# A change to a kernel

A Trainium2 kernel in raw Bass. Each change is traced through the code before it is run; then its result is given, and at the end why.

## The inputs

From the reference program:

~~~python
D_MODEL = 1024
BATCH = 1
SEQ = 256
DEPTH = 1
CONV_DIM = D_MODEL
CONV_KERNEL = 31
SSM_EXPAND = 2
SSM_DIM = SSM_EXPAND * D_MODEL
SSM_HEAD_DIM = 64
SSM_HEADS = SSM_DIM // SSM_HEAD_DIM
SSM_GROUPS = 4
SSM_STATE = 128
SSM_CONV = 4
SSM_CHUNK = 128
SSM_BC = 2 * SSM_GROUPS * SSM_STATE
FFN_DIM = 2816
FFN_CONV = 3
DN_ALPHA = (2 * DEPTH) ** 0.25
DN_BETA = (8 * DEPTH) ** -0.25
LN_EPS = 1e-5
RMS_EPS = 1e-5
IN_SIZES = (2 * CONV_DIM, SSM_DIM, SSM_DIM + SSM_BC, SSM_HEADS, D_MODEL, D_MODEL)
IN_DIM = sum(IN_SIZES)
MOBA_HEADS = 8
MOBA_HEAD_DIM = 64
MOBA_BLOCK = 256
MOBA_TOPK = 3
MOBA_Q_CHUNK = 64
DIFF_HEADS = 4
DIFF_HEAD_DIM = 64
ATTN_Q_BLOCK = 128
ROPE_THETA = 10000.0
N_GROUPS = 4
EXPERTS_PER_GROUP = 8
N_EXPERTS = N_GROUPS * EXPERTS_PER_GROUP
EXPERT_TOPK = 2
D_EXPERT = 512
NORM_EPS = 1e-6
NEG_INF = -1e30
MOBA_WIDTH = MOBA_HEADS * MOBA_HEAD_DIM
DIFF_QK_WIDTH = DIFF_HEADS * 2 * DIFF_HEAD_DIM
DIFF_V_WIDTH = DIFF_HEADS * 2 * DIFF_HEAD_DIM
def setup_inputs(seed=0):
    out = dict(first_inputs(seed))
    for name, value in second_inputs(seed + 1).items():
        if name != "x":
            out[name + "_2"] = value
    return out
def setup_inputs(seed=0):
    import zlib
    import numpy as np
    out = dict(_drawn_inputs(seed))
    spreads = {}
    factors = {'conv_dw_b': 6.866,
     'conv_ln_g': 5.606,
     'conv_ln_b': 8.0,
     'ssm_conv_b': 8.0,
     'ssm_d': 8.0,
     'ssm_norm_w': 3.841,
     'ffn_dw_b': 6.535,
     'b_ada_2': 2.769,
     'norm1_g_2': 8.0,
     'lambda_q1_2': 6.506,
     'lambda_k1_2': 5.391,
     'lambda_k2_2': 5.193,
     'diff_subln_g_2': 8.0,
     'norm2_g_2': 4.307,
     'b_group_2': 6.414,
     'b_expert_2': 8.0,
     'final_g_2': 2.947}
    for name, (base, spread) in spreads.items():
        noise = np.random.default_rng([zlib.crc32(name.encode()), seed]).standard_normal(out[name].shape)
        drawn = base * np.exp(spread * noise) if base else spread * noise
        out[name] = jnp.asarray(drawn.astype(out[name].dtype))
    for name, factor in factors.items():
        out[name] = (out[name] * factor).astype(out[name].dtype)
    return out
~~~

## The kernel

This version passes the check below. Parts that the changes do not touch are left out, as marked.

~~~python
from contextlib import ExitStack
import concourse.bass as bass
from concourse import mybir
P = 128
F32 = mybir.dt.float32
I32 = mybir.dt.int32
BF16 = mybir.dt.bfloat16
ALU = mybir.AluOpType
ACT = mybir.ActivationFunctionType
AX_X = mybir.AxisListType.X
ds = bass.ds
T = 256
TT = T // P
D = 1024
KD = D // P
# ... lines 16 to 26 left out
E_ = 32
EG = 4
EP = E_ // EG
DE = 512
CAP = 64
# ... lines 32 to 56 left out
def tile_order():
    def some(name, a, b):
# ... lines 59 to 71 left out
SLOT = 4096
def tiles_of(name):
    return [n for (k, _), n in TILE.items() if k == name]
def U0(name):
    return UNIT[name][0]
def program(nc, x, params, consts, final_rows, c_rows, w_in, w_conv_out, w_ssm_out, w_o, w_up, w_down, w_ada, w_in2, w_pm, w_pd, w_out2,
            w_route, w_gate_e, w_up_e, w_down_e, out):
    with ExitStack() as ctx:
        def sb(name, n, dt=F32):
            return ctx.enter_context(nc.sbuf_tensor(name, [P, n], dt))
        def sem(name):
            return ctx.enter_context(nc.semaphore(name))
        def v3(ap, b):
            return ap.rearrange("p (a b) -> p a b", b=b)
        par_t, con_t = sb("par", NPAR), sb("con", NCON)
        def par(name, a=0, n=None):
            o, w = PAR[name]
            return par_t[:, o + a:o + a + (w - a if n is None else n)]
        def con(name):
            o, w = CON[name]
            return con_t[:, o:o + w]
        def par_at(name, j):
# ... lines 94 to 101 stand in the diff
        wroute = sb("wroute", KD * (EG + E_))
        hT_t, resid_t, sc1_t, sc2_t = sb("hT", KD * T), sb("resid", KD * T), sb("scratch1", KD * T), sb("scratch2", KD * T)
        hT, resid, scr1, scr2 = v3(hT_t[:], T), v3(resid_t[:], T), v3(sc1_t[:], T), v3(sc2_t[:], T)
        region = sb("region", KF * T)
        stat = sb("stat", 4 * T)
        small = sb("small", 448)
# ... lines 108 to 111 left out
        x_tok = carve(arena, TT * D)
        conv_t = x_tok
        glu_v = carve(arena, KD * (T + CK - 1))
        xbc_t = carve(arena, KX * T)
        z_t = carve(arena, KS * T)
        ga_t = carve(arena, KS * T)
        yz_t = carve(arena, KS * T)
        assert at[0] <= 6 * SLOT
        x_tok, conv_o, glu_v, xbcT, zs, gates, yz = (v3(x_tok, D), v3(conv_t, T), v3(glu_v, T + CK - 1), v3(xbc_t, T),
# ... lines 121 to 160 left out
        first_down = region[:, 0:SLOT]
# ... lines 162 to 207 left out
        r_el, r_hot1, r_hot2 = (rcarve(TT * E_, E_) for _ in range(3))
        r_top, r_tmp, r_m1, r_m2, r_e2, r_gs, r_w1, r_w2 = (rcarve(TT) for _ in range(8))
        cnt_f, cnt_i = sb("cnt_f", 1), sb("cnt_i", 1, I32)
        bank = [ctx.enter_context(nc.psum_tensor(f"bank{b}", [P, 512], F32)) for b in range(8)]
        g2_bank = [bank[TILE["out2", t] % NB] for t in (0, 3)]
        spread_bank = [bank[6], bank[7], bank[4], bank[5]]
        sems = {}
        def sem_(name):
            if name not in sems:
                sems[name] = sem(name)
            return sems[name]
# ... lines 219 to 226 stand in the diff
        final_in, out_written = sem("final_in"), sem("out_written")
        class Own:
            def __init__(self, eng, sm):
                self.eng, self.sm, self.n = eng, sm, 0
            def do(self, ins):
# ... lines 232 to 244 left out
        def wait_read(eng, n, turn=0):
            eng.wait_ge(tile_read[n % NB], n // NB + 2 + turn)
# ... lines 247 to 249 left out
        def wait_tile(eng, name, t, turn=0):
            eng.wait_ge(tile_done, TILE[name, t] + 1 + NB * turn)
            return bank[TILE[name, t] % NB]
        def norm_count(p, h=0):
            return {"cn": 1, "n1": 2 + h, "n2": 4, "r1": 5}[p]
        TOK = (slice(0, P), slice(P, T))
        def read_sem(name, t):
            return tile_read[TILE[name, t] % NB]
        def arrived(n):
            names = [k for m in range(n % 2, n + 1, 2) for k, (u, c) in UNIT.items() if u <= m < u + c]
            return sum(32 if k in HALVES else 16 for k in names)
# ... lines 261 to 266 left out
        wada = w_ada.rearrange("(m p) d -> p m d", p=P)
        wge = w_gate_e.rearrange("e (p k) n -> p e (k n)", p=P)
        wue = w_up_e.rearrange("e (p k) n -> p e (k n)", p=P)
        wde = w_down_e.rearrange("e (p k) n -> p e (k n)", p=P)
        wup2 = w_up.rearrange("(p k) (h n) -> p k h n", p=P, h=2)
# ... lines 272 to 278 stand in the diff
                if b + 1 < NPASS:
                    further_passes(eng, n_max, do_pass, b + 1)
                    eng.sem_inc(sem_("passes_done"), 1)
        block = ctx.enter_context(nc.Block())
        @block.sync
        def _(sp):
            for c in range(TT):
                sp.dma_start(x_tok[:, c, :], x[c * P:(c + 1) * P, :]).then_inc(x_in[c], 16)
            def last_use(n):
                name = [k for k, (u, c) in UNIT.items() if u <= n < u + c][0]
                u, units, tiles = n - U0(name), UNIT[name][1], len(tiles_of(name))
                if name == "down":
                    return (tile_done, TILE[name, u // 2] + 1) if u % 2 else (sem_("down_unit"), u // 2 + 1)
                return tile_done, TILE[name, (u + 1) * tiles // units - 1] + 1
            def load(name, u, shape, src, turn=0):
                n = U0(name) + u
# ... lines 295 to 301 left out
                if n == 0:
                    for h, arrival in enumerate((sem_("first_rows"), dense_in[0])):
                        sp.dma_start(shape(dense[0])[:, h * KD // 2:(h + 1) * KD // 2, :],
                                     src[:, h * KD // 2:(h + 1) * KD // 2, :]).then_inc(arrival, 16)
                elif name in HALVES:
                    for h in range(2):
                        sp.dma_start(shape(dense[n % 2])[:, :, h, :], src[:, :, h, :]).then_inc(dense_in[n % 2], 16)
                else:
                    sp.dma_start(shape(dense[n % 2]), src).then_inc(dense_in[n % 2], 16)
# ... lines 311 to 319 left out
            def halves(t):
                return t[:].rearrange("p (k h n) -> p k h n", k=KD, h=2)
# ... lines 322 to 328 left out
            def load_ada(i, turn=0):
                if i >= 2:
                    sp.wait_ge(sem_("ada_summed"), turn * 8 + 4 * (i - 1))
                sp.dma_start(v3(expert[4 + i % 2], D), wada[:, ds(turn * 8 + i * 4, 4), :]
                             ).then_inc(sem_(f"ada_in{i % 2}"), 16)
            def up(u, i=0):
                load("up", u, halves, wup2[:, :, :, ds(i * 512 + u * 256, 256)], i)
            up(0)
            up(1)
# ... lines 338 to 341 left out
            with sp.Fori(0, 4) as i:
                for u in (2, 3):
                    up(u, i)
                    load_ada(u, i)
            up(10)
            for u in range(8):
                load("down", u, lambda t: v3(t[:, 0:KF * P], P), wdn[:, :, u * P:(u + 1) * P])
                if u < 2:
                    load_ada(10 + u)
# ... lines 351 to 468 stand in the diff
            for c, half, ready, n in ((0, 0, "out_ready", 1), (0, 1, "rows_std", 1 + 3), (1, 1, "out_ready", 3),
                                      (1, 0, "rows_std", 1 + 4)):
                sp.wait_ge(sem_(ready), n)
                sp.dma_start(out[c * P:(c + 1) * P, half * 512:(half + 1) * 512],
                             out_t[:, c, half * 512:(half + 1) * 512]).then_inc(out_written, 16)
            sp.wait_ge(out_written, 64)
        @block.gpsimd
        def _(pool):
# ... lines 477 to 507 left out
            def ffn_product(t, turn=0):
                pool.wait_ge(sem_("silu_gate"), t + 1 + 4 * turn)
# ... lines 510 to 517 left out
            def gain_rows(b):
                added = 4 + 4 * NPAIR * (b + 1)
                for n, (c, half) in enumerate(((0, 0), (1, 0), (0, 1))):
                    part = slice(half * 512, (half + 1) * 512)
# ... lines 522 to 524 left out
            pool.wait_ge(sem_("counted"), 1)
            n_max = pool.value_load(cnt_i[0:1, 0:1], min_val=0, max_val=T)
# ... lines 527 to 530 left out
        def _(pe):
            mm, tr = nc.tensor.matmul, nc.tensor.transpose
            def open_tile(name, t, turn=0):
                n = TILE[name, t]
                pe.wait_ge(tile_read[n % NB], n // NB + 1 + turn)
                return bank[n % NB]
            def have(name, u, turn=0):
                n = U0(name) + u
                pe.wait_ge(dense_in[n % 2], arrived(n) + turn * (32 if name in HALVES else 16))
# ... lines 540 to 718 left out
                    b = v3((bank[TILE["up", j] % NB] if h else open_tile("up", j))[:], T)
# ... lines 720 to 749 left out
                b = v3(open_tile("down", t)[:], T)
# ... lines 751 to 815 left out
            for a in range(16):
# ... lines 817 to 821 left out
                def some(k0, k1):
# ... lines 823 to 845 left out
                tile("out2", t, 0, KD, lambda k, m: w[:, k, (2 * (t % 2) + m) * P:(2 * (t % 2) + m + 1) * P], gates2, ready,
                     **more)
# ... lines 848 to 857 left out
            def route_pair(t):
                wait_read(pe, TILE["out2", t])
# ... lines 860 to 867 left out
            out2_tile(3, half=sem_("first_half"), between=lambda: route_pair(2), second=out2_bank[1][:, T:2 * T])
# ... lines 869 to 871 left out
            wait_read(pe, TILE["out2", 3])
# ... lines 873 to 889 left out
            def gather(r, v, chunks, parts=True):
                if chunks[0] == 0:
                    pe.wait_ge(sem_("sel_ready"), v + 1)
                    if parts:
                        pe.wait_ge(sem_("x_rest"), 4)
                which = [(x, sel_b) for x in row_part] if parts else [(r_tok, sel)]
                for m in chunks:
                    for c in range(TT):
                        for n, (x, s) in enumerate(which):
                            last = mm(bank[m // 4][:, (m % 4) * 2 * CAP:(m % 4 + 1) * 2 * CAP],
                                      x[:, c, m * P:(m + 1) * P], s[:, r, c * 2 * CAP:(c + 1) * 2 * CAP],
                                      start=(c, n) == (0, 0), stop=(c, n) == (TT - 1, len(which) - 1))
                last.then_inc(sem_("gathered"), 1)
            def turn_selection(r, v):
                pe.wait_ge(sem_("sel_ready"), v + 1)
                pe.wait_ge(sem_("weights_ready"), v + 1)
                pe.wait_ge(sem_("y_added"), v * 4 + 1)
                for c in range(TT):
                    slots = sel_b[:, r, c * 2 * CAP:(c + 1) * 2 * CAP]
                    mm(bank[6][:, c * P:(c + 1) * P], slots, ident_b[:], start=True, stop=True)
                for c in range(TT):
                    slots = sel_b[:, r, c * 2 * CAP:(c + 1) * 2 * CAP]
                    last = mm(bank[6][:, T:T + 6], slots, w_pair[:, r, c * 6:(c + 1) * 6], start=c == 0, stop=c == 1)
                last.then_inc(sem_("selT_done"), 1)
            def both(dst, tokens, w, k_n, done, ready=None, marks=(), some=None):
                for k in range(k_n) if some is None else some:
                    if k in marks:
                        last.then_inc(sem_("first_half"), 1)
                    if ready is not None:
                        ready(k)
                    for e in range(2):
                        last = mm(dst[e * CAP:(e + 1) * CAP, :], tokens(k, e), w[e][:, k, :], start=k == 0,
                                  stop=k == k_n - 1)
# ... lines 923 to 978 stand in the diff
                    columns(1, "down_used")
            def spread(r, v, last=False):
                pe.wait_ge(sem_("selT_ready"), v + 1)
                for half in range(2):
                    part = slice(half * 512, (half + 1) * 512)
                    pe.wait_ge(sem_("oute_ready"), v * 2 + (1 + half))
                    if last:
                        for c in range(TT):
                            mm(spread_bank[2 * half + c][:], selT_whole[:, c * P:(c + 1) * P], out_num[:, part], start=True,
                               stop=True).then_inc(sem_("spread_done"), 1)
                        continue
                    numbers = (upper_half(out_num[:, part]), upper_half(out_rest[:, part]), out_last[:, part])
                    for n, x in enumerate(numbers):
                        for c in range(TT):
# ... lines 993 to 1030 stand in the diff
            own = Own(act, act_step)
            act.dma_start(con_t[:, 0:P], consts[:, 0:P]).then_inc(sem_("ln_in"), 16)
            act.dma_start(par_t[:, 0:16], params[:, 0:16]).then_inc(sem_("ln_in"), 16)
            def norm(p, src, ready, b=None, func=ACT.Identity, dst=None, after=None):
                if ready is not None:
# ... lines 1036 to 1040 left out
                if b is not None:
                    for k in range(KD):
                        act.wait_ge(sem_("norm_scaled"), KD * norm_count(p) - KD + k + 1)
                        f(dst[:, k, :], dst[:, k, :], func, bias=b(k)).then_inc(sem_(p + "_out"), 1)
                        if after is not None:
# ... lines 1046 to 1141 left out
            for h in range(2):
                tok = TOK[h]
                for q in range(2):
                    part = slice(4 * q, 4 * q + 4)
                    act.wait_ge(sem_("norm_centred"), 4 + 2 * h + q + 1)
                    f(scr2[:, part, tok], scr1[:, part, tok], ACT.Square).then_inc(sem_("n1_sq"), 1)
                act.wait_ge(sem_("norm_var"), norm_count("n1", h))
                f(stat[:, T:2 * T][:, tok], stat[:, 0:T][:, tok], ACT.Sqrt).then_inc(sem_("norm_std"), 1)
                for k in range(KD):
                    act.wait_ge(sem_("norm_scaled"), KD * norm_count("n1", h) - KD + k + 1)
# ... lines 1152 to 1156 left out
            def silu_gate(t, turn=0):
                act.wait_ge(sem_("ffn_conv"), t + 1 + 4 * turn)
                if t >= 2:
                    act.wait_ge(sem_("act_ready"), t - 1 + 4 * turn)
# ... lines 1161 to 1172 left out
            def next_square(k0, k1):
                act.wait_ge(sem_("norm_scaled"), KD * norm_count("n2") - KD + k1)
                f(scr2[:, k0:k1, :], resid[:, k0:k1, :], ACT.Square).then_inc(sem_("r1_sq"), 1)
# ... lines 1176 to 1198 left out
            for t in range(8):
                b = wait_tile(act, "qk", t)
                for to in range(0, P, 32):
                    part, other = slice(to, to + 32), slice(to ^ 32, (to ^ 32) + 32)
# ... lines 1203 to 1243 left out
            pieces = (slice(0, 512), slice(512, 768), slice(768, 1024))
# ... lines 1245 to 1249 left out
            def copy_rows(c, q):
                rows = bank[4 + 2 * c + min(q, 1)][:, (0, 0, 256)[q]:(512, 256, 512)[q]]
                f(r_tok[:, c, pieces[q]], rows, ACT.Copy).then_inc(sem_("rows_read"), 1)
# ... lines 1253 to 1268 left out
            for half in range(2):
                act.wait_ge(sem_("g2_done"), half + 1)
                f(g2_row[:, half * 512:(half + 1) * 512], g2_bank[half][:], ACT.Copy
                  ).then_inc(sem_("g2_read"), 1)
# ... lines 1273 to 1283 left out
            def silu_gates(v):
                act.wait_ge(sem_("gate_used"), v + 1)
# ... lines 1286 to 1289 left out
            def pair(r, v, more=True, between=None):
                silu_gates(v)
                if between is not None:
                    between()
                read_selT(r, v, last=not more)
                read_hidT(v)
                if more:
                    read_gathered(1 - r, v + 1)
# ... lines 1298 to 1305 left out
            def moe_pass(b):
                v = b * NPAIR
                read_gathered(0, v)
                pair(0, v)
                if b == 0:
                    act.wait_ge(sem_("counted"), 1)
                    n_max = act.value_load(cnt_i[0:1, 0:1], min_val=0, max_val=T)
                    act.wait_ge(sem_("rows_read"), 6)
                    act.wait_ge(sem_("down_used"), 1)
                    scale_rows()
                pair(1, v + 1, between=second_parts if b == 0 else None)
                with act.Fori(0, NPAIR // 2 - 2) as i:
                    pair(0, i * 2 + (v + 2))
                    pair(1, i * 2 + (v + 3))
                pair(0, v + NPAIR - 2)
                pair(1, v + NPAIR - 1, more=False)
                f(mx[:, 1:2], ones[:, 0:1], ACT.Sqrt)
                added = 4 + 4 * NPAIR * (b + 1)
                def square(n, c, half, total):
                    part = slice(half * 512, (half + 1) * 512)
                    act.wait_ge(sem_("y_added"), added - 3 + n)
                    f(x_rows[:, c, part], r_tok[:, c, part], ACT.Square, accum_out=ssum[:, total:total + 1]
                      ).then_inc(sem_("squared"), 1)
                    act.wait_ge(sem_("squared"), 5 + 4 * b + n + 1)
                square(0, 0, 0, 0)
                square(1, 1, 0, 1)
                square(2, 0, 1, 2)
                act.wait_ge(sem_("rows_var"), 1 + 3 * b + 1)
                f(out_scale[:, 0:1], ssum[:, 2:3], ACT.Sqrt, scale=1.0 / D, bias=half_var[:, 0:1]).then_inc(sem_("rows_std"), 1)
                square(3, 1, 1, 3)
                act.wait_ge(sem_("rows_var"), 1 + 3 * b + 2)
                f(out_scale[:, 1:2], ssum[:, 3:4], ACT.Sqrt, scale=1.0 / D, bias=half_var[:, 1:2]).then_inc(sem_("rows_std"), 1)
                act.wait_ge(sem_("rows_var"), 1 + 3 * b + 3)
                act.wait_ge(sem_("act_ready"), KF + 3 * b + 3)
                f(out_t[:, 0, 512:1024], out_t[:, 0, 512:1024], ACT.Copy, scale=out_scale[:, 0:1]).then_inc(sem_("rows_std"), 1)
                act.wait_ge(sem_("out_ready"), 3 * b + 2)
                f(out_t[:, 1, 0:512], out_t[:, 1, 0:512], ACT.Copy, scale=out_scale[:, 1:2]).then_inc(sem_("rows_std"), 1)
                return n_max if b == 0 else None
            n_max = moe_pass(0)
            further_passes(act, n_max, moe_pass)
        @block.vector
        def _(dve):
# ... lines 1348 to 1353 left out
            def norm(p, src, dst, g, eps, centre=True, filler=lambda: None):
# ... lines 1355 to 1366 left out
                ts(stat[:, 0:T], bank[7][:, 0:T], 1.0 / D, eps, ALU.mult, ALU.add).then_inc(sem_("norm_var"), 1)
# ... lines 1368 to 1540 left out
            def open_gate(name, t, first):
                b = wait_tile(dve, name, t)
                part = gates[:, first + 2 * t:first + 2 * t + 2, :]
                stt(part, part, 1.0, v3(b[:], T), ALU.add, ALU.mult).then_inc(read_sem(name, t), 1)
# ... lines 1545 to 1555 left out
            wait_all_read(dve, "gate")
# ... lines 1557 to 1578 left out
            for h in range(2):
# ... lines 1580 to 1587 left out
                for q in range(2):
                    part = slice(4 * q, 4 * q + 4)
# ... lines 1590 to 1595 left out
                ts(stat[:, 0:T][:, tok], bank[7][:, tok], 1.0 / D, LN_EPS, ALU.mult, ALU.add).then_inc(sem_("norm_var"), 1)
# ... lines 1597 to 1601 left out
            def ffn_conv(t, turn=0):
                b = wait_tile(dve, "up", t, turn)
                if t >= 2:
                    dve.wait_ge(sem_("act_ready"), t - 1 + 4 * turn)
# ... lines 1606 to 1616 left out
                dve.sem_inc(read_sem("up", t), 1)
                dve.sem_inc(sem_("ffn_conv"), 1)
            def ada_sum(i, turn=0):
                dve.wait_ge(sem_(f"ada_in{i % 2}"), turn * 16 + (i // 2 + 1) * 16)
                w = v3(expert[4 + i % 2], D)
                for m in range(4):
                    stt(w[:, m, :], w[:, m, :], 1.0, c_act, ALU.mult, ALU.mult,
                        accum_out=mod[:, ds(turn * 8 + (4 * i + m), 1)]).then_inc(sem_("ada_summed"), 1)
            dve.wait_ge(sem_("norm_scaled"), KD * norm_count("n1", 1))
# ... lines 1626 to 1653 left out
            for t in range(3):
                b = wait_tile(dve, "down", t)
                tt(resid[:, 2 * t:2 * t + 2, :], v3(b[:], T), resid[:, 2 * t:2 * t + 2, :],
                   ALU.add).then_inc(read_sem("down", t), 1)
                wait_read(dve, TILE["down", t])
# ... lines 1659 to 1662 left out
            wait_tile(dve, "down", 3)
            tt(resid[:, 7, :], bank[6][:, 0:T], resid[:, 7, :], ALU.add).then_inc(sem_("n2_part"), 1)
            dve.wait_ge(sem_("n2_part"), 3)
            dve.sem_inc(read_sem("down", 3), 1)
# ... lines 1667 to 1674 left out
            ts(var, bank[7][:, 0:T], 1.0 / D, LN_EPS, ALU.mult, ALU.add).then_inc(sem_("norm_var"), 1)
# ... lines 1676 to 1683 left out
            stt(var, bank[7][:, 0:T], 1.0 / D, eps_var, ALU.mult, ALU.add).then_inc(sem_("norm_var"), 1)
# ... lines 1685 to 1790 left out
            for t in range(3):
                b = wait_tile(dve, "out2", t)
                do(add_branch(2 * t, b[:, 0:T]))
                add_branch(2 * t + 1, b[:, T:2 * T]).then_inc(read_sem("out2", t), 1)
            dve.wait_ge(sem_("first_half"), 1)
            add_branch(6, bank[TILE["out2", 3] % NB][:, 0:T]).then_inc(sem_("lg_bias"), 1)
            wait_tile(dve, "out2", 3)
            add_branch(7, bank[TILE["out2", 1] % NB][:, T:2 * T]).then_inc(read_sem("out2", 3), 1)
# ... lines 1799 to 1805 left out
            ts(rsum[:, 0:2], rsum[:, 0:2], 1.0 / D, NORM_EPS, ALU.mult, ALU.add).then_inc(sem_("rows_var"), 1)
# ... lines 1807 to 1816 left out
                do(tt(hot, con("place")[:, 0:n].unsqueeze(1).to_broadcast([P, TT, n]), per_tile(tmp, n), keep))
# ... lines 1818 to 1855 left out
            def select(own, r, pair, v, first=False):
                if not first:
                    dve.wait_ge(sem_("selT_done"), v - 1)
                places = [((c * 2 + e) * CAP, pair * 2 + (c * E_ + e)) for c in range(TT) for e in range(2)]
                if first:
                    at_slot = sel[:, r, :].rearrange("p (c e s) -> p c e s", c=TT, e=2)
                    slot = con("slot").unsqueeze(1).unsqueeze(1).to_broadcast([P, TT, 2, CAP])
                    place = v3(rank[:], E_)[:, :, 2 * r:2 * r + 2].unsqueeze(3).to_broadcast([P, TT, 2, CAP])
# ... lines 1864 to 1869 left out
                for n, (o, col) in enumerate(places):
                    ins = ts(sel_b[:, r, o:o + CAP], con("slot"), rank[:, ds(col, 1)], None, ALU.is_equal)
                    own.do(ins) if n < 3 or (first and r == 0) else ins.then_inc(sem_("sel_ready"), 1)
                V.tensor_copy(v3(w_pair[:, r, :], 6), w_part[:, :, ds(pair * 6, 6)]).then_inc(sem_("weights_ready"), 1)
            def add_spread(v, some=range(4)):
                for q in some:
                    dve.wait_ge(sem_("spread_done"), v * 4 + (q + 1))
                    dve.wait_ge(sem_("y_added"), v * 4 + (q + 1))
                    part = r_tok[:, q % 2, (q // 2) * 512:(q // 2 + 1) * 512]
                    tt(part, part, spread_bank[q][:], ALU.add).then_inc(sem_("y_added"), 1)
            def hidden(v):
                dve.wait_ge(sem_("gate_silu"), v + 1)
                dve.wait_ge(sem_("up_used"), v + 1)
# ... lines 1883 to 1888 left out
            def read_out(own, r, v, last=False):
                for half, done in enumerate(("down_half", "down_used")):
                    part = slice(half * 512, (half + 1) * 512)
                    dve.wait_ge(sem_(done), v + 1)
# ... lines 1893 to 1915 left out
            def finish_rows(own, b, v):
                add_spread(v, (0, 1, 2))
                dve.wait_ge(sem_("squared"), 5 + 4 * b + 1)
                ts(half_var[:, 0:1], ssum[:, 0:1], 1.0 / D, NORM_EPS, ALU.mult, ALU.add).then_inc(sem_("rows_var"), 1)
                add_spread(v, (3,))
                dve.wait_ge(sem_("squared"), 5 + 4 * b + 2)
                ts(half_var[:, 1:2], ssum[:, 1:2], 1.0 / D, NORM_EPS, ALU.mult, ALU.add).then_inc(sem_("rows_var"), 1)
                dve.wait_ge(final_in, 16)
                dve.wait_ge(sem_("y_added"), 4 + 4 * NPAIR * (b + 1))
# ... lines 1925 to 1934 left out
            def moe_pass(b, own):
                for r in range(2):
                    select(own, r, r, b * NPAIR + r, first=b == 0)
                    if b == 0 and r == 0:
                        own.do(V.tensor_reduce(cnt_f[:], bank[4][:, 2 * E_:3 * E_], AX_X, ALU.max))
                        V.tensor_copy(cnt_i[:], cnt_f[:]).then_inc(sem_("counted"), 1)
                if b == 0:
                    dve.wait_ge(sem_("g2_read"), 2)
                v = b * NPAIR
                pair_step(own, 0, 0, v, spread_last=False)
                if b == 0:
                    dve.wait_ge(sem_("counted"), 1)
                    n_max = dve.value_load(cnt_i[0:1, 0:1], min_val=0, max_val=T)
                    split_rows(own)
                pair_step(own, 1, 1, v + 1)
                turns = NPAIR // 2 - 2
                with dve.Fori(0, turns) as i:
                    own.turns(i, 18, turns)
                    pair_step(own, 0, i * 2 + 2, i * 2 + (v + 2))
                    pair_step(own, 1, i * 2 + 3, i * 2 + (v + 3))
                own.end()
                pair_step(own, 0, NPAIR - 2, v + NPAIR - 2, more=False)
                pair_step(own, 1, NPAIR - 1, v + NPAIR - 1, more=False, last=True)
                finish_rows(own, b, v + NPAIR - 1)
                return n_max if b == 0 else None
            n_max = moe_pass(0, own)
            again = Own(dve, sem_("dve_more_step"))
            def more(b):
# ... lines 1963 to 1967 left out
def kernel(**inputs):
# ... lines 1969 to 2005 left out
    tables = {
# ... lines 2007 to 2011 left out
        "place": np.broadcast_to(E_ - np.arange(E_, dtype=f32), (P, E_)),
        "seg_pick": ((i % H)[:, None] == np.arange(H)[None, :]).astype(f32),
    }
    consts = np.ascontiguousarray(np.concatenate([tables[n] for n, _ in CONSTS], axis=1).astype(f32))
    arrays = {"params": params, "consts": consts, "final_g": np.ascontiguousarray(every(in_order(a["final_g_2"]))),
              "c_rows": np.ascontiguousarray(every(a["c_2"])), "x": in_order(a["x"][0])}
    for n in IN[1:]:
        if n == "w_route":
            arrays[n] = np.concatenate([a["w_group_2"][0], a["w_expert_2"][0]], axis=1)
        elif n == "w_ada_2":
            arrays[n] = np.ascontiguousarray(in_order(np.reshape(a[n][0], (D, 6, D))).reshape(D, -1).T)
        elif n in ("w_o", "w_ffn_down", "w_out_2", "w_gate_2", "w_up_2", "w_down_2"):
# ... lines 2024 to 2030 stand in the diff
    r = run_bass_kernel_spmd(nc, [{f"in_{n}": np.ascontiguousarray(v) for n, v in arrays.items()}], core_ids=[0])
    return r.results[0]["out"].reshape(T, KD, P).transpose(0, 2, 1).reshape(1, T, D)
~~~

## The check

Each version is built for the chip and then run in the instruction-level simulator with its race detector on. The run must end, and the outputs must be finite and agree with the reference within bounds. A version can fail by a data race, a semaphore race, a deadlock, NaN or inf, wrong values, a read of memory that it has not written, or a refusal by the build. The simulator fills memory that was never written with NaN and refuses most reads of bytes that still belong to an earlier tile.

## Change 1, to the kernel above

~~~diff
--- before.py
+++ after.py
@@ -94,8 +94,10 @@
             return par_t[:, ds(j + PAR[name][0], 1)]
         ident, upper, before, ones = (con(n) for n in ("ident", "upper", "before", "ones"))
         dense = [sb(f"dense{s}", SLOT) for s in range(2)]
-        arena = sb("arena", 6 * SLOT)
-        expert = [arena[:, s * SLOT:(s + 1) * SLOT] for s in range(6)]
+        arena = sb("arena", 7 * SLOT)
+        expert = [arena[:, s * SLOT:(s + 1) * SLOT] for s in range(7)]
+        last_dense = U0("out2") % 2
+        ring = expert[0:4] + [expert[6], expert[4], dense[last_dense][:], dense[1 - last_dense][:], expert[5]]
         gate_slot = [[expert[0], expert[1]], [dense[0][:], dense[1][:]]]
         up_slot, down_slot = [expert[2], expert[3]], [expert[4], expert[5]]
         wdt = sb("wdt", KD * H)
@@ -219,8 +221,7 @@
         params_in, consts_in, wdt_in, wroute_in = (sem(n) for n in ("params_in", "consts_in", "wdt_in", "wroute_in"))
         x_in = [sem(f"x_in{c}") for c in range(TT)]
         dense_in = [sem(f"dense_in{s}") for s in range(2)]
-        gate_in = [[sem(f"gate_in{r}_{e}") for e in range(2)] for r in range(2)]
-        up_in, down_in = ([sem(f"{n}_in{e}") for e in range(2)] for n in ("up", "down"))
+        gate_in, up_in, down_in = ([sem(f"{n}_in{r}") for r in range(2)] for n in ("gate", "up", "down"))
         tile_done = sem("tile_done")
         tile_read = [sem(f"tile_read{b}") for b in range(NB)]
         act_step, dve_step = sem("act_step"), sem("dve_step")
@@ -272,7 +273,25 @@
         wglu2 = w_in[:, 0:2 * D].rearrange("(p k) (h n) -> p k h n", p=P, h=2)
         NPAIR = E_ // 2
         NPASS = T // CAP
-        EARLY = 6
+        KIND = ("gate", "up", "down")
+        AHEAD = len(ring)
+        PIECES = (4, 4, 4, 4, 2, 2, 2, 2, 2, 2, 2)
+        def place_of(kind, e, pair):
+            i = 6 * pair + 2 * KIND.index(kind) + e
+            return i - (i > 4)
+        def matrix_at(place):
+            i = place + (place >= 4)
+            return KIND[i % 6 // 2], i % 2, i // 6
+        def slot_of(kind, e, pair):
+            return first_down if (kind, e, pair) == ("down", 0, 0) else ring[place_of(kind, e, pair) % AHEAD]
+        def arrivals(kind, e, pair):
+            if (kind, e, pair) == ("down", 0, 0):
+                return 1
+            place = place_of(kind, e, pair) - AHEAD
+            return PIECES[place] if 0 <= place < len(PIECES) else 1
+        def arrived_pair(kind, pair, b=0, turn=0):
+            n = sum(arrivals(kind, e, p) for e in range(2) for p in range(pair % 2, (pair if b == 0 else NPAIR - 1) + 1, 2))
+            return 16 * n + (32 * ((b - 1) * NPAIR // 2 + pair // 2 + 1 + turn) if b else 0)
         def further_passes(eng, n_max, do_pass, b=1):
             with eng.If(n_max > b * CAP):
                 do_pass(b)
@@ -351,118 +370,107 @@
             def load_expert(slot, arrival, w, e, pair):
                 src = w[:, ds(pair * 2 + e, 1), :].rearrange("p e n -> p (e n)")
                 sp.dma_start(slot, src).then_inc(arrival, 16)
-            def load_gates(r, pair):
-                for e in range(2):
-                    load_expert(gate_slot[r][e], gate_in[r][e], wge, e, pair)
-            def load_ups(pair):
-                for e in range(2):
-                    load_expert(up_slot[e], up_in[e], wue, e, pair)
-            def load_downs(pair):
-                for e in range(2):
-                    load_expert(down_slot[e], down_in[e], wde, e, pair)
-            def load_last_downs():
-                def piece(e, k0, k1, n0, n1, arrival):
-                    sp.dma_start(v3(down_slot[e], D)[:, k0:k1, n0:n1],
-                                 v3(wde[:, E_ - 2 + e, :], D)[:, k0:k1, n0:n1]).then_inc(arrival, 16)
-                for e in range(2):
-                    piece(e, 0, 2, 0, D, down_in[e])
-                for half in range(2):
-                    for e in range(2):
-                        piece(e, 2, 4, half * 512, (half + 1) * 512, sem_(f"last_down{half}"))
-            load_gates(0, 0)
+            inputs, arrival = dict(zip(KIND, (wge, wue, wde))), dict(zip(KIND, (gate_in, up_in, down_in)))
+            def load_matrix(kind, e, pair):
+                load_expert(slot_of(kind, e, pair), arrival[kind][pair % 2], inputs[kind], e, pair)
+            for e in range(2):
+                load_matrix("gate", e, 0)
             sp.wait_ge(sem_("ada_summed"), 48)
-            load_ups(0)
+            for e in range(2):
+                load_matrix("up", e, 0)
             for u, c in enumerate((0, 512, 1536, 2048)):
                 load("qk", u, flat, wi2[:, :, c:c + 512])
             for u, c in enumerate((1024, 2560)):
                 load("v", u, flat, wi2[:, :, c:c + 512])
             stage("gate2", 4, flat, lambda u: wi2[:, :, ds(u * 512 + 3072, 512)])
+            load_matrix("down", 1, 0)
             load("proj_m", 0, lambda t: v3(t[:], D), wpm)
             load("proj_d", 0, lambda t: v3(t[:], D), wpd)
             sp.wait_ge(sem_("ossq_done"), 1)
-            load_expert(first_down, down_in[0], wde, 0, 0)
+            load_matrix("down", 0, 0)
             stage("out2", 2, flat, lambda u: wo2[:, :, ds(u * 512, 512)])
-            sp.wait_ge(down_in[0], 16)
-            load_expert(down_slot[0], down_in[0], wde, 0, 1)
-            first = U0("out2") % 2
+            load_matrix("gate", 0, 1)
             sp.wait_ge(tile_done, TILE["out2", 1] + 1)
-            load_expert(gate_slot[1][first], gate_in[1][first], wge, first, 1)
+            load_matrix("gate", 1, 1)
             sp.wait_ge(tile_done, TILE["out2", 3] + 1)
-            load_expert(down_slot[1], down_in[1], wde, 1, 0)
-            load_expert(gate_slot[1][1 - first], gate_in[1][1 - first], wge, 1 - first, 1)
+            load_matrix("up", 0, 1)
+            load_matrix("up", 1, 1)
             sp.wait_ge(sem_("masked"), 16)
             sp.dma_start(final_g, final_rows).then_inc(final_in, 16)
-            def refill(r, pair, v):
-                sp.wait_ge(sem_("gate_used"), v)
-                load_gates(r, pair + 1)
-                sp.wait_ge(sem_("up_used"), v)
-                load_ups(pair)
-                sp.wait_ge(sem_("down_used"), v)
-                load_downs(pair)
-            def refill_by_pieces(pair):
-                told = 2 if pair == 1 else 9
-                def pieces(slots, arrival, w, of, n, used):
-                    nonlocal told
-                    for q in range(n):
-                        if q == n - 1:
-                            sp.wait_ge(sem_(used), pair)
-                        else:
-                            sp.wait_ge(sem_("first_half"), told)
-                            told = told + 1
-                        part = slice(q * SLOT // n, (q + 1) * SLOT // n)
-                        for e in (0, 1) if len(slots) == 2 else (1,):
-                            sp.dma_start(slots[e][:, part] if len(slots) == 2 else slots[0][:, part], w[:, 2 * of + e, part]
-                                         ).then_inc(arrival[e], 16)
-                r = (pair + 1) % 2
-                pieces(gate_slot[r], gate_in[r], wge, pair + 1, 4 if pair == 1 else 2, "gate_used")
-                pieces(up_slot, up_in, wue, pair, 4 if pair == 1 else 2, "up_used")
-                pieces(down_slot if pair == 2 else down_slot[1:], down_in, wde, pair, 2, "down_used")
-            def refill_in_turn(r, pair, v):
-                sp.wait_ge(sem_("up_used"), v)
-                load_ups(pair)
-                sp.wait_ge(sem_("down_used"), v)
-                load_downs(pair)
-                sp.wait_ge(sem_("gate_used"), v)
-                load_gates(r, pair + 1)
-            def halves(slots, w, pair, first_half, arrival):
+            def piece(place, q, n):
+                kind, e, pair = matrix_at(place)
+                part = slice(q * SLOT // n, (q + 1) * SLOT // n)
+                sp.dma_start(slot_of(kind, e, pair)[:, part], inputs[kind][:, 2 * pair + e, part]
+                             ).then_inc(arrival[kind][pair % 2], 16)
+            def pieces(places, n, marks, used, pair):
+                for q in range(n):
+                    if q < n - 1:
+                        sp.wait_ge(sem_("first_half"), marks + q)
+                    else:
+                        sp.wait_ge(sem_(used), pair + 1)
+                    for place in places:
+                        piece(place, q, n)
+            pieces((AHEAD, AHEAD + 1), 4, 2, "gate_used", 0)
+            pieces((AHEAD + 2, AHEAD + 3), 4, 5, "up_used", 0)
+            pieces((AHEAD + 4,), 2, 8, "down_used", 0)
+            pieces((AHEAD + 5, AHEAD + 6), 2, 9, "gate_used", 1)
+            pieces((AHEAD + 7, AHEAD + 8), 2, 10, "up_used", 1)
+            pieces((AHEAD + 9, AHEAD + 10), 2, 11, "down_used", 1)
+            def halves_of(places, first):
+                for half in range(2):
+                    for place in places:
+                        kind, e, pair = matrix_at(place)
+                        part = slice(half * SLOT // 2, (half + 1) * SLOT // 2)
+                        sp.dma_start(slot_of(kind, e, pair)[:, part], inputs[kind][:, 2 * pair + e, part]
+                                     ).then_inc(arrival[kind][pair % 2] if half else sem_(first), 16)
+            def last_downs():
+                def part(e, k0, k1, n0, n1, told):
+                    sp.dma_start(v3(slot_of("down", e, NPAIR - 1), D)[:, k0:k1, n0:n1],
+                                 v3(wde[:, E_ - 2 + e, :], D)[:, k0:k1, n0:n1]).then_inc(told, 16)
+                for e in range(2):
+                    part(e, 0, 2, 0, D, arrival["down"][1])
                 for half in range(2):
                     for e in range(2):
-                        part = slice(half * SLOT // 2, (half + 1) * SLOT // 2)
-                        sp.dma_start(slots[e][:, part], w[:, 2 * pair + e, part]
-                                     ).then_inc(arrival[e] if half else sem_(first_half), 16)
-            def last_refills(v):
-                sp.wait_ge(sem_("up_used"), v)
-                halves(up_slot, wue, NPAIR - 2, "late_up", up_in)
-                sp.wait_ge(sem_("down_used"), v)
-                load_downs(NPAIR - 2)
-                sp.wait_ge(sem_("gate_used"), v)
-                halves(gate_slot[1], wge, NPAIR - 1, "late_gate", gate_in[1])
-                sp.wait_ge(sem_("up_used"), v + 1)
-                halves(up_slot, wue, NPAIR - 1, "late_up", up_in)
-                sp.wait_ge(sem_("down_used"), v + 1)
-                load_last_downs()
-            def rest(v):
-                first = 0
-                if v == 0:
-                    refill_by_pieces(1)
-                    refill_by_pieces(2)
-                    first = 2
-                with sp.Fori(0, (EARLY - first) // 2) as i:
-                    refill(0, i * 2 + (1 + first), i * 2 + (v + 1 + first))
-                    refill(1, i * 2 + (2 + first), i * 2 + (v + 2 + first))
-                with sp.Fori(0, (NPAIR - EARLY) // 2 - 2) as i:
-                    refill_in_turn(0, i * 2 + (1 + EARLY), i * 2 + (v + 1 + EARLY))
-                    refill_in_turn(1, i * 2 + (2 + EARLY), i * 2 + (v + 2 + EARLY))
-                refill_in_turn(0, NPAIR - 3, v + NPAIR - 3)
-                last_refills(v + NPAIR - 2)
-            rest(0)
+                        part(e, 2, 4, half * 512, (half + 1) * 512, sem_(f"last_down{half}"))
+            def room(place):
+                kind, e, pair = matrix_at(place - AHEAD)
+                sp.wait_ge(sem_(f"{kind}_used"), pair + 1)
+            for place in range(AHEAD + len(PIECES), 6 * NPAIR - 1):
+                kind, e, pair = matrix_at(place)
+                in_halves = (kind, pair) in (("up", NPAIR - 2), ("gate", NPAIR - 1), ("up", NPAIR - 1))
+                if in_halves or (kind, pair) == ("down", NPAIR - 1):
+                    if e == 0:
+                        room(place)
+                        room(place + 1)
+                        if in_halves:
+                            halves_of((place, place + 1), f"late_{kind}{pair}")
+                        else:
+                            last_downs()
+                else:
+                    room(place)
+                    load_matrix(kind, e, pair)
             sp.wait_ge(sem_("counted"), 1)
             n_max = sp.value_load(cnt_i[0:1, 0:1], min_val=0, max_val=T)
+            def load_again(kind, slots, r, pair):
+                for e in range(2):
+                    load_expert(slots[e], arrival[kind][r], inputs[kind], e, pair)
+            def refill(r, pair, v, more=True):
+                if more:
+                    sp.wait_ge(sem_("gate_used"), v)
+                    load_again("gate", gate_slot[1 - r], 1 - r, pair + 1)
+                sp.wait_ge(sem_("up_used"), v)
+                load_again("up", up_slot, r, pair)
+                sp.wait_ge(sem_("down_used"), v)
+                load_again("down", down_slot, r, pair)
             def more(b):
-                sp.wait_ge(sem_("gate_used"), b * NPAIR)
-                load_gates(0, 0)
-                refill(1, 0, b * NPAIR)
-                rest(b * NPAIR)
+                v = b * NPAIR
+                sp.wait_ge(sem_("down_used"), v)
+                load_again("gate", gate_slot[0], 0, 0)
+                with sp.Fori(0, NPAIR // 2 - 1) as i:
+                    refill(0, i * 2, i * 2 + v)
+                    refill(1, i * 2 + 1, i * 2 + (v + 1))
+                refill(0, NPAIR - 2, v + NPAIR - 2)
+                refill(1, NPAIR - 1, v + NPAIR - 1, more=False)
                 sp.wait_ge(sem_("rows_std"), 1 + 4 * (b + 1))
                 sp.wait_ge(sem_("out_ready"), 3 * (b + 1))
             further_passes(sp, n_max, more)
@@ -923,56 +931,52 @@
                 if done is not None:
                     last.then_inc(sem_(done), 1)
                 return last
-            def gate(r, v, nth=None, late=None):
+            def gate(r, v, w, there, nth=None, late=None):
                 def tokens_ready(k):
-                    if late is not None and k == KD // 2:
+                    if late and k == KD // 2:
                         weights_ready()
                     if nth == 0:
                         pe.wait_ge(sem_("xe_ready"), k + 1)
                     elif k % 4 == 0:
                         pe.wait_ge(sem_("xe_ready"), v * KD + (k + 4))
                 def weights_ready():
-                    for e in range(2):
-                        pe.wait_ge(gate_in[r][e], (v - r) * 8 + (16 if nth is not None else 32 if r else 64))
-                if late is None:
+                    pe.wait_ge(gate_in[r], there("gate"))
+                if late:
+                    pe.wait_ge(sem_(late), 32)
+                else:
                     weights_ready()
-                else:
-                    pe.wait_ge(sem_("late_gate"), 32 * late)
                 both(bank[2], lambda k, e: xe[:, r, (k * 2 + e) * CAP:(k * 2 + e + 1) * CAP],
-                     [v3(gate_slot[r][e], DE) for e in range(2)], KD, "gate_used", tokens_ready,
+                     [v3(x, DE) for x in w], KD, "gate_used", tokens_ready,
                      () if nth is None else (4,) if nth else (2, 4, 6))
-            def up(r, v, nth=None, late=None):
+            def up(r, v, w, there, nth=None, late=None):
                 def weights_ready(k):
                     if late is not None and k == 0:
-                        pe.wait_ge(sem_("late_up"), 32 * late)
+                        pe.wait_ge(sem_(late), 32)
                     if k == (0 if late is None else KD // 2):
-                        for e in range(2):
-                            pe.wait_ge(up_in[e], v * 16 + 16 + 16 * (4 if nth is None else 3 * nth))
+                        pe.wait_ge(up_in[r], there("up"))
                 both(bank[3], lambda k, e: xe[:, r, (k * 2 + e) * CAP:(k * 2 + e + 1) * CAP],
-                     [v3(up_slot[e], DE) for e in range(2)], KD, "up_used", weights_ready,
+                     [v3(x, DE) for x in w], KD, "up_used", weights_ready,
                      marks=() if nth is None else (4,) if nth else (2, 4, 6))
             def turn_hidden(v):
                 pe.wait_ge(sem_("hid_ready"), v + 1)
                 for k in range(4):
                     last = tr(bank[2][:, k * P:(k + 1) * P], hid[:, k * P:(k + 1) * P], ident)
                 last.then_inc(sem_("hidT_done"), 1)
-            def down(v, b=0, last=False, nth=None):
+            def down(r, v, w, there, in_pieces=False, nth=None):
                 pe.wait_ge(sem_("hidT_ready"), v + 1)
                 pe.wait_ge(sem_("y_added"), v * 4 + 4)
-                for e in range(2):
-                    pe.wait_ge(down_in[e], v * 16 + 16 + 16 * (e + 1 if nth is None else e * nth))
-                slots = [first_down, down_slot[1]] if nth == 0 else down_slot
+                pe.wait_ge(down_in[r], there("down"))
                 def columns(half, done, some=None):
                     return both(bank[4 + half], lambda k, e: hidT[:, k * P + e * CAP:k * P + (e + 1) * CAP],
-                         [v3(w, D)[:, :, half * 512:(half + 1) * 512] for w in slots], 4, done, some=some)
-                if last or nth is not None:
+                         [v3(x, D)[:, :, half * 512:(half + 1) * 512] for x in w], 4, done, some=some)
+                if in_pieces or nth is not None:
                     columns(0, None, (0, 1))
                     rows = columns(1, None, (0, 1))
-                    if not last:
+                    if nth is not None:
                         rows.then_inc(sem_("first_half"), 1)
                     for half, done in enumerate(("down_half", "down_used")):
-                        if last:
-                            pe.wait_ge(sem_(f"last_down{half}"), 32 * (b + 1))
+                        if in_pieces:
+                            pe.wait_ge(sem_(f"last_down{half}"), 32)
                         columns(half, done, (2, 3))
                 else:
                     columns(0, "down_half")
@@ -993,38 +997,50 @@
                             ins = mm(spread_bank[2 * half + c][:], selT[:, r, c * P:(c + 1) * P], x, start=n == 0, stop=n == 2)
                             if n == 2:
                                 ins.then_inc(sem_("spread_done"), 1)
-            def pair(r, v, b, spread_last=True, parts=True, more=True, nth=None, late_gate=None, late_up=None):
-                gate(r, v, nth, late_gate)
+            def pair(r, v, w, there, spread_last=True, parts=True, more=True, nth=None, late_gate=None, late_up=None,
+                     in_pieces=False):
+                gate(r, v, w["gate"], there, nth, late_gate)
                 if spread_last:
                     spread(1 - r, v - 1)
-                up(r, v, nth, late_up)
+                up(r, v, w["up"], there, nth, late_up)
                 turn_selection(r, v)
                 if more:
                     gather(1 - r, v + 1, range(0, 4), parts)
                 turn_hidden(v)
                 if more:
                     gather(1 - r, v + 1, range(4, KD), parts)
-                down(v, b, last=not more, nth=nth)
-            def moe_pass(b):
+                down(r, v, w["down"], there, in_pieces, nth)
+            def first_pass():
+                gather(0, 0, range(0, 4), parts=False)
+                gather(0, 0, range(4, KD), parts=False)
+                pe.wait_ge(sem_("g2_read"), 2)
+                for p in range(NPAIR):
+                    w = {kind: [slot_of(kind, e, p) for e in range(2)] for kind in KIND}
+                    pair(p % 2, p, w, lambda kind: arrived_pair(kind, p), spread_last=p > 0, parts=p > 0,
+                         more=p < NPAIR - 1, nth=p if p < 2 else None, late_gate=f"late_gate{p}" if p == NPAIR - 1 else None,
+                         late_up=f"late_up{p}" if p >= NPAIR - 2 else None, in_pieces=p == NPAIR - 1)
+                    if p == 0:
+                        pe.wait_ge(sem_("counted"), 1)
+                        n_max = pe.value_load(cnt_i[0:1, 0:1], min_val=0, max_val=T)
+                spread(1, NPAIR - 1, last=True)
+                return n_max
+            def again(b):
                 v = b * NPAIR
-                gather(0, v, range(0, 4), parts=b > 0)
-                gather(0, v, range(4, KD), parts=b > 0)
-                if b == 0:
-                    pe.wait_ge(sem_("g2_read"), 2)
-                pair(0, v, b, spread_last=False, parts=b > 0, nth=None if b else 0)
-                if b == 0:
-                    pe.wait_ge(sem_("counted"), 1)
-                    n_max = pe.value_load(cnt_i[0:1, 0:1], min_val=0, max_val=T)
-                pair(1, v + 1, b, nth=None if b else 1)
+                def one(r, p, turn=0, **more):
+                    w = {"gate": gate_slot[r], "up": up_slot, "down": down_slot}
+                    pair(r, v + p + 2 * turn, w, lambda kind: arrived_pair(kind, p, b, turn), **more)
+                gather(0, v, range(0, 4))
+                gather(0, v, range(4, KD))
+                one(0, 0, spread_last=False)
+                one(1, 1)
                 with pe.Fori(0, NPAIR // 2 - 2) as i:
-                    pair(0, i * 2 + (v + 2), b)
-                    pair(1, i * 2 + (v + 3), b)
-                pair(0, v + NPAIR - 2, b, late_up=2 * b + 1)
-                pair(1, v + NPAIR - 1, b, more=False, late_gate=b + 1, late_up=2 * b + 2)
+                    one(0, 2, i)
+                    one(1, 3, i)
+                one(0, NPAIR - 2)
+                one(1, NPAIR - 1, more=False)
                 spread(1, v + NPAIR - 1, last=True)
-                return n_max if b == 0 else None
-            n_max = moe_pass(0)
-            further_passes(pe, n_max, moe_pass)
+            n_max = first_pass()
+            further_passes(pe, n_max, again)
         @block.scalar
         def _(act):
             f = nc.scalar.activation
@@ -2024,7 +2040,7 @@
             arrays[n] = in_order(a[n][0])
         else:
             arrays[n] = a[n][0]
-    nc = bacc.Bacc("TRN2", target_bir_lowering=False, num_devices=1)
+    nc = bacc.Bacc("TRN2", target_bir_lowering=False, num_devices=1, dynamic_dma_scratch_size=512)
     ap = {n: nc.dram_tensor(f"in_{n}", v.shape, F32, kind="ExternalInput").ap() for n, v in arrays.items()}
     out = nc.dram_tensor("out", (T, D), F32, kind="ExternalOutput").ap()
     program(nc, ap["x"], ap["params"], ap["consts"], ap["final_g"], ap["c_rows"], *[ap[n] for n in IN[1:]], out)
~~~

### Trace

1. The diff, hunk by hunk.
   - Hunk 1: `arena` grows from 6 to 7 SLOTs, `expert` gets a seventh slice, and `ring` lists nine slots.
   - Hunk 2: `gate_in`, `up_in` and `down_in` become two semaphores each, chosen by pair parity and shared by both experts.
   - Hunk 3: adds `place_of`, `matrix_at`, `slot_of`, `arrivals` and `arrived_pair`.
   - Hunk 4 (SP): the first pass is unrolled over places 0 to 94. Later passes use `load_again` into the old fixed slots.
   - Hunks 5 and 6 (PE): `gate`, `up` and `down` take slots and a wait count. `first_pass` is unrolled and `again` serves b >= 1.
   - Hunk 7: `dynamic_dma_scratch_size=512`.

2. Numbering. i = 6*pair + 2*kind + e. i = 0..3 are places 0..3, i = 5 is place 4, and i = 6 is place 5. (down,0,0) also computes to 4, but `slot_of` and `arrivals` both catch it first. `matrix_at(4)` gives i = 5, which is down, e 1, pair 0, so the inverse holds. Pair 0 has gates in expert[0] and [1], ups in expert[2] and [3], down 1 in expert[6] and down 0 in `first_down`. Pair 1 has gates in expert[4] and dense[last], and ups in dense[1-last] and expert[5]. Its downs, places 9 and 10, use ring[0] and ring[1]. No two live entries share a slot.

3. Do the early loads overwrite something live?
   - expert[4] previously took down(0,1) at the same point after `stage("out2", ...)`; now it takes gate(0,1). The removed `sp.wait_ge(down_in[0], 16)` waited for a DMA into `region`, not for a reader of expert[4]. Its other effect was to separate two DMAs on `down_in[0]`, and the second now increments `gate_in[1]`.
   - dense[last] is written after `TILE["out2", 1] + 1`. Dense[1-last] and expert[5] are written after `TILE["out2", 3] + 1`. The removed code used those same waits for the same buffers.
   - expert[6] is new bytes beyond `assert at[0] <= 6 * SLOT`, so the printed arena carve does not reach it.

4. Pieces of pair 0. `first_half` is 1 after out2.
   - Gate 0 marks (2,4,6) give 2, 3 and 4. `pieces((9, 10), 4, 2, "gate_used", 0)` waits for 2, 3, 4, then gate_used 1. A quarter is 1024 elements, which is two k of 512, matching the k already read.
   - Up 0 marks give 5, 6 and 7. Places 11 and 12 (gates of pair 2) go to ring[2] and [3], the up slots.
   - Down 0 gives 8 after both column halves of k 0,1. Place 13 (up 0, pair 2) writes ring[4] = expert[6], whose first half is exactly those two k of 1024.

5. Pieces of pair 1. Marks 9, 10 and 11 come from gate, up and down with nth=1.
   - Places 14, 15 are up 1 and down 0 of pair 2, into ring[5] and [6], gate 1's slots; gate_used 2.
   - Places 16, 17 are down 1 of pair 2 and gate 0 of pair 3, into ring[7] and [8]; up_used 2.
   - Places 18, 19 are gate 1 and up 0 of pair 3, into ring[0] and [1]; down_used 2.

   All eleven places have the counts in `PIECES`: four 4s, then seven 2s.

6. Arrival totals.
   - Pair 0: gate_in[0] 32, up_in[0] 32, down_in[0] 1+1 = 32.
   - Pair 1: gate 32, up 32, down 4+4 = 128 on down_in[1].
   - Pair 2: gates 2+4+4 = 10, so 160; ups 2+2+2 = 6, so 96; downs 96.
   - Pair 3: up 0 is place 19 (2 pieces) and up 1 is place 20 (1 load), so up_in[1] = 2+3 = 5, or 80.

   Each equals the issued DMAs times 16.

7. Can a later pair's DMA meet an earlier wait on a shared semaphore? The Trainium skill's DMA page warns of this for two DMAs in flight. From pair 1 on, the same kind of pair p+2 is twelve places on, and its room is the use of the matrix three places on. For gate 0 that is up 1 of pair p; for up 0, down 1 of pair p; for down 0, gate 1 of pair p+1. PE issues those after the earlier wait, and the release is on a completed matmul. In the piece phase gates of pair 2 start at first_half 5, past gate 0's wait; downs of pair 2 start at 9, past down 0's wait. The waits ask for the full total of everything issued so far, so a partial count cannot satisfy them. Both experts sharing one semaphore is harmless, since PE waits for both together.

8. Middle trip. Place 20: `room(20)` takes `matrix_at(11)`, gate 0 pair 2, so gate_used 3; slot 20 % 9 = 2, which is where place 11 lives. Room is always nine places back in PE's order of use, so SP never waits for a use that needs an unissued load. No cycle appears.

9. Last trips.
   - Up 14 is places 85, 86: rooms down 1 of 12 and gate 0 of 13.
   - Gate 15 is 89, 90: rooms up 1 and down 0 of 13.
   - Up 15 is 91, 92: rooms down 1 of 13 and gate 0 of 14.
   - Downs 15 are 93, 94: rooms gate 1 and up 0 of 14. The range ends at 95, exclusive.

   First halves go to `late_up14`, `late_gate15` and `late_up15`, 32 each, and PE waits on those same names; second halves add one each to the parity semaphore, read at k = 4. `last_downs` puts k 0,1 on down_in[1] and the rest on `last_down0/1`, 32 each, waited before k 2,3 of that column half. All counts agree.

10. Other engines' signals. The unrolled PE pass keeps spread_last, parts, more, nth and the `g2_read` and `counted` waits of pairs 0 and 1. gate_used, up_used, down_half and down_used still rise once per pair, so the ACT and DVE loops see unchanged values. Pair 15 adds no `first_half`, as before.

11. Further passes, b = 1: SP waits down_used 16, so every ring reader is finished, then fills gate_slot[0]. `refill(0,0,16)` fills gate_slot[1], up_slot and down_slot. `refill(1,1,17)` waits gate_used 17 before gate 2. PE's count is all sixteen pairs' arrivals of that parity plus 32*(0 + pair//2 + 1 + turn); for p = 2, turn 0 this is +64 on gate_in[0], after gates 0 and 2. For p = 14 it is +256, eight pairs. Parity is right: gate pair+1 uses 1-r. Expressions such as `v + p + 2 * turn` have the form of existing `t + 1 + 4 * turn`.

12. Space. The arena adds 16384 bytes per partition. The Trainium skill's SBUF page gives 16 KiB of descriptor scratch by default; 512 would release 15872, a net growth of 512 bytes. The full total cannot be formed, as several allocations are left out. The scratch serves GpSimd-issued DMAs; the printed ones are issued by SP and ACT. GpSimd lines 477 to 507 are left out, so this is residual risk only.

13. Any aliases of `expert` or `dense` in lines 121 to 160 and 162 to 207 are left out. Old code rotated all the same slots, except the new expert[6], through pair 15 or refilled them for pass 1 before the rows ended, which gives no printed sign of a late alias. Names such as `w`, `arrival` and `inputs` are bound before use.

14. Weighing. The riskiest new access is a nine-slot refill over weights still being multiplied, with parity-shared semaphores. It closes on `sp.wait_ge(sem_(f"{kind}_used"), pair + 1)` with `matrix_at(place - AHEAD)`, and on the exact totals in `arrived_pair`. What remains is the net 512 bytes and the small scratch. The forecast is a pass.

Verdict before the run: it passes the check (chance of passing: 85 in 100).

### Result

The version passed the check. It also gave the right result on a Trainium2 chip.

## Why change 1 passed

A near version failed with a semaphore race:

~~~text
SemaphoreRace: SP (I-503) increments semaphore 135:late_up from 32 to 48 and is not ordered after PE (I-5294)'s wait for it >= 32, which can be met by SP (I-487) (incremented it to 16), SP (I-488) (incremented it to 32) and also by SP (I-488) (incremented it to 32) and this update: on hardware the wait may pass after either.
~~~

From that version to this one:

~~~diff
--- before.py
+++ after.py
@@ -444,5 +444,5 @@
                         room(place + 1)
                         if in_halves:
-                            halves_of((place, place + 1), f"late_{kind}")
+                            halves_of((place, place + 1), f"late_{kind}{pair}")
                         else:
                             last_downs()
@@ -932,5 +932,5 @@
                     last.then_inc(sem_(done), 1)
                 return last
-            def gate(r, v, w, there, nth=None, late=False):
+            def gate(r, v, w, there, nth=None, late=None):
                 def tokens_ready(k):
                     if late and k == KD // 2:
@@ -943,5 +943,5 @@
                     pe.wait_ge(gate_in[r], there("gate"))
                 if late:
-                    pe.wait_ge(sem_("late_gate"), 32)
+                    pe.wait_ge(sem_(late), 32)
                 else:
                     weights_ready()
@@ -952,5 +952,5 @@
                 def weights_ready(k):
                     if late is not None and k == 0:
-                        pe.wait_ge(sem_("late_up"), 32 * late)
+                        pe.wait_ge(sem_(late), 32)
                     if k == (0 if late is None else KD // 2):
                         pe.wait_ge(up_in[r], there("up"))
@@ -998,5 +998,5 @@
                             if n == 2:
                                 ins.then_inc(sem_("spread_done"), 1)
-            def pair(r, v, w, there, spread_last=True, parts=True, more=True, nth=None, late_gate=False, late_up=None,
+            def pair(r, v, w, there, spread_last=True, parts=True, more=True, nth=None, late_gate=None, late_up=None,
                      in_pieces=False):
                 gate(r, v, w["gate"], there, nth, late_gate)
@@ -1018,6 +1018,6 @@
                     w = {kind: [slot_of(kind, e, p) for e in range(2)] for kind in KIND}
                     pair(p % 2, p, w, lambda kind: arrived_pair(kind, p), spread_last=p > 0, parts=p > 0,
-                         more=p < NPAIR - 1, nth=p if p < 2 else None, late_gate=p == NPAIR - 1,
-                         late_up={NPAIR - 2: 1, NPAIR - 1: 2}.get(p), in_pieces=p == NPAIR - 1)
+                         more=p < NPAIR - 1, nth=p if p < 2 else None, late_gate=f"late_gate{p}" if p == NPAIR - 1 else None,
+                         late_up=f"late_up{p}" if p >= NPAIR - 2 else None, in_pieces=p == NPAIR - 1)
                     if p == 0:
                         pe.wait_ge(sem_("counted"), 1)
~~~

The place most easily broken is the end of the first pass, where two pairs of `up` weights arrive in halves. With nine slots, SP issues up 15 (places 91 and 92) after `room` has seen down 1 of pair 13 and gate 0 of pair 14, that is `down_used` 14 and `gate_used` 15. PE signals that gate before the spread that precedes up 14's wait. Nothing orders up 15's first-half DMAs after that wait.

The near version put both pairs on `late_up`: SP (I-503) raises it from 32 to 48 while PE (I-5294)'s wait for 32 may be open. The message names both instructions, and on hardware the wait could then pass with up 14's half not fully landed.

`f"late_{kind}{pair}"`, with `late_up=f"late_up{p}"` and `pe.wait_ge(sem_(late), 32)`, gives each pair its own semaphore with 32 as its full total. The kernel before the change shared `late_up` safely because `sp.wait_ge(sem_("up_used"), v + 1)` held the last pair's halves until up 14 was done.

The deciding rule comes from the message: a wait must not be meetable by a different set of increments. The DMA skill page says the same of two DMAs in flight on one semaphore.

The second halves are safe by parity: up 14 uses `up_in[0]`, up 15 `up_in[1]`.

The trace in hindsight. The forecast was right. Steps 7 and 9 carried it: step 7 tested the parity semaphores, since from pair 1 on a kind's pair p+2 is twelve places on and its room three places past the matrix of pair p; step 9 listed the last rooms correctly and matched the `late_up14` and `late_up15` names. Beyond listing the rooms, step 9 checked names and totals, and where PE waits; it did not ask whether up 15 can be issued before up 14's wait, which is the reason the names differ. Steps 12 and 13 left the space total, the small scratch and unseen aliases open. The build and simulator pass settle them for the simulator, and the chip run shows a right result with the same build. Whether either run took a further pass is not shown.

To carry over. When a refill scheme is changed so that loads run further ahead, take each semaphore shared by two loads that are not waited for together, and check that the later load's issue is still ordered after the earlier load's wait, or after the increments which that wait counts; a matching total alone does not show it.
